# A change to a kernel

A Trainium2 kernel in Tile. Each change is traced through the code before it is run; then its result is given, and at the end why.

## The inputs

From the reference program:

~~~python
D_MODEL = 1024
BATCH = 1
SEQ = 1024
DEPTH = 1
PLE_DIM = 256
ATT_HEADS = 8
ATT_KV_HEADS = 2
HEAD_DIM = 64
ATT_WIDTH = ATT_HEADS * HEAD_DIM
KV_WIDTH = ATT_KV_HEADS * HEAD_DIM
WINDOW = 128
BLOCK_Q = 128
ROPE_THETA = 10000.0
RWKV_HEADS = 8
RWKV_HEAD = 64
RWKV_WIDTH = RWKV_HEADS * RWKV_HEAD
DECAY_LORA = 64
AAA_LORA = 64
GATE_LORA = 128
RWKV_GN_EPS = 64e-5
ATT_COLS = ATT_WIDTH + 2 * KV_WIDTH
SHIFT_COLS = 3 * RWKV_WIDTH + DECAY_LORA + AAA_LORA + GATE_LORA
GATE_COLS = 2 * D_MODEL
IN_WIDTH = ATT_COLS + SHIFT_COLS + GATE_COLS
N_GROUPS = 4
EXPERTS_PER_GROUP = 8
N_EXPERTS = N_GROUPS * EXPERTS_PER_GROUP
TOP_K = 2
D_EXPERT = 512
MOE_BLOCK = 256
NORM_EPS = 1e-6
NEG_INF = -1e30
kernel_name = "hybrid_swa_rwkv7_hiermoe_block"
~~~

The reference program's inputs, by name, type and shape:

~~~text
x: float32 [1, 1024, 1024]
p: float32 [1, 1, 1024, 256]
positions: int32 [1, 1024]
ln_mix: float32 [1, 1024]
w_in: float32 [1, 1024, 4608]
mu_shift: float32 [1, 1792]
w0: float32 [1, 512]
w_decay_up: float32 [1, 64, 512]
a0: float32 [1, 512]
w_aaa_up: float32 [1, 64, 512]
w_gate_up: float32 [1, 128, 512]
k_k: float32 [1, 512]
k_a: float32 [1, 512]
r_k: float32 [1, 512]
ln_x_w: float32 [1, 512]
ln_x_b: float32 [1, 512]
sinks: float32 [1, 8]
w_branch_att: float32 [1, 512, 1024]
w_branch_rwkv: float32 [1, 512, 1024]
w_out: float32 [1, 1024, 1024]
ln_moe: float32 [1, 1024]
w_group: float32 [1, 1024, 4]
b_group: float32 [1, 4]
w_expert: float32 [1, 1024, 32]
b_expert: float32 [1, 32]
w_gate_e: float32 [1, 32, 1024, 512]
w_up_e: float32 [1, 32, 1024, 512]
w_down_e: float32 [1, 32, 512, 1024]
ln_ple: float32 [1, 1024]
w_ple_gate: float32 [1, 1024, 1024]
w_ple_proj: float32 [1, 256, 1024]
ln_final: float32 [1024]
~~~

## The kernel

This version passes the check below. Parts that the changes do not touch are left out, as marked.

~~~python
import math
from contextlib import ExitStack, nullcontext
from itertools import chain
import concourse.bass as bass
import concourse.tile as tile
from concourse import mybir
from concourse._compat import with_exitstack
F32 = mybir.dt.float32
F32R = mybir.dt.float32r
I32 = mybir.dt.int32
U32 = mybir.dt.uint32
AF = mybir.ActivationFunctionType
ALU = mybir.AluOpType
AX = mybir.AxisListType
PSUM = bass.MemoryType.PSUM
DRAM = bass.MemoryType.DRAM
S = 1024
D = 1024
NT = 8
NE = 32
CAP = 88
KEEP = {"1": (29, 36, 36, 999), "0": (50, 999), "x": (0, 999)}
NOV = 24
NEC = 12
ROUTE_LAG = 7
F_FR, F_PR, F_CH, F_INV = 2, 1, 1, 2
DE = 512
NS = 2.0 ** 26
NEP = {"ep": 4, "eb": 5}
VEC = {}
# ... lines 31 to 33 left out
    VEC[_n] = slice(_o, _o + _c)
    _o += _c
NV = _o
CA = {}
# ... lines 38 to 42 left out
NCA = _o
CB = {}
# ... lines 45 to 49 left out
NCB = _o
def _splits(c, bits, n):
    out = []
    for _ in range(n):
        m, e = math.frexp(c)
        q = math.floor(m * (1 << bits))
        p = math.ldexp(q, e - bits)
        out.append(p)
        c -= p
    return out
class Kern:
    def __init__(self, tc, a):
        self.tc, self.nc, self.a = tc, tc.nc, a
    def mm(self, out, l, r, start=True, stop=True, skip=False):
        return self.nc.tensor.matmul(out, l, r, start=start, stop=stop, skip_group_check=skip)
    def tr(self, out, in_):
        k = in_.shape[0]
        return self.nc.tensor.transpose(out, in_, self.ident[:k, :k])
    def ptile(self, tag="w", bufs=None):
        return self.ps.tile([128, 512], F32, name="ps_" + tag, tag="py" if tag == "mm2" else tag, bufs=bufs or self.psb[tag])
    def blk(self, z, name, dt=F32):
        pool, n = self.big[z]
        return pool.tile([128, 4096], dt, name=name, tag="b" + z, bufs=n)
    def split_into(self, hi, lo, raw):
        self.nc.scalar.activation(hi, raw, AF.Copy)
        self.nc.vector.tensor_sub(lo, raw, hi.bitcast(F32))
    def split(self, raw, n, tag, bufs=2, eng=None):
        nc = self.nc
        shp = list(raw.shape)
        wh = self.wp.tile(shp, F32R, name=tag + "h", tag=tag + "h", bufs=bufs)
        wl = self.wp.tile(shp, F32R, name=tag + "l", tag=tag + "l", bufs=bufs)
        nc.scalar.activation(wh, raw, AF.Copy)
        (eng or nc.vector).tensor_tensor(wl, raw, wh.bitcast(F32), op=ALU.subtract)
        return wh, wl
    def stage_a_load(self, xp, ts):
        xs = []
        for t in ts:
            x = xp.tile([128, D], F32, name="x", bufs=8)
            self.nc.sync.dma_start(x, self.a["x"][t * 128:(t + 1) * 128, :])
            xs.append(x)
        return xs
    def stage_a(self, xp, xs, hh, hl, hf):
        nc = self.nc
        for x in xs:
# ... lines 94 to 96 left out
        sl = slice(hf * 512, hf * 512 + 512)
# ... lines 98 to 103 left out
        for k in range(8):
# ... lines 105 to 112 left out
            nc.vector.scalar_tensor_tensor(hl[k][:, sl], p, g, hh[k][:, sl].bitcast(F32),
                                           op0=ALU.mult, op1=ALU.subtract)
    def gemm_steps(self, p, wh, wl, hh, hl, hf, nk, k0=0, k1=None):
        sl = slice(hf * 512, hf * 512 + 512)
        for k in range(k0, k1 or nk):
            self.mm(p, wh[:, k, :], hh[k][:, sl], start=(k == 0), stop=False)
            self.mm(p, wh[:, k, :], hl[k][:, sl], start=False, stop=False)
            self.mm(p, wl[:, k, :], hh[k][:, sl], start=False, stop=(k == nk - 1))
            yield
    def chunk_gemm(self, wh, wl, hh, hl, hf, nk=8, tag="mm"):
        p = self.ptile(tag)
        for _ in self.gemm_steps(p, wh, wl, hh, hl, hf, nk):
            pass
        return p
    def w_cols(self, w, c0, n=128, nk=8):
        raw = self.wp.tile([128, 8, 128], F32, name="raw", tag="raw", bufs=2)
        v = raw[:, :nk, :n]
        self.nc.sync.dma_start(v, w.rearrange("(k p) n -> p k n", p=128)[:, :, c0:c0 + n])
        return v
    def w_chunks(self, w, c0, c1, nk=8):
        for c in range(c0 // 128, c1 // 128):
            wh, wl = self.split(self.w_cols(w, c * 128, nk=nk), 128, "w")
            yield c, wh, wl
    def stage_b_rwkv(self, hh, hl):
        nc = self.nc
        for c, wh, wl in self.w_chunks(self.a["w_in"], 768, 2560):
# ... lines 139 to 141 left out
            for hf in range(2):
                p = self.chunk_gemm(wh, wl, hh, hl, hf)
                t1 = self.ep.tile([128, 512], F32, name="t1", tag="ep", bufs=NEP["ep"])
# ... lines 145 to 154 left out
    def qkv_out(self, c, hf, p):
        t1 = self.ep.tile([128, 512], F32, name="t1", tag="ep", bufs=NEP["ep"])
        self.nc.scalar.activation(t1, p, AF.Copy)
        self.nc.sync.dma_start(self.qkvd[c, :, hf * 512:hf * 512 + 512], t1)
    def stage_b_qkv(self, hh, hl, c0):
        for c, wh, wl in self.w_chunks(self.a["w_in"], c0 * 128, 768):
            for hf in range(2):
                self.qkv_out(c, hf, self.chunk_gemm(wh, wl, hh, hl, hf))
    def stage_b_gates(self, hh, hl):
# ... lines 164 to 166 left out
        for c in range(20, 36):
# ... lines 168 to 172 left out
            for hf, k0, k1 in order:
# ... lines 174 to 178 left out
                t1 = self.ep.tile([128, 512], F32, name="t1", tag="ep", bufs=NEP["ep"])
# ... lines 180 to 182 left out
    def fill(self, n):
        for _ in range(n):
            next(self.filler, None)
    def rope_tables(self, pool):
        nc = self.nc
        MAGIC = 12582912.0
        n = 256
        pi = pool.tile([128, 8], I32, name="pos_i")
        nc.sync.dma_start(pi, self.a["positions"].rearrange("(t p) -> p t", p=128))
        pf = pool.tile([128, 8], F32, name="pos_f")
        nc.vector.tensor_copy(pf, pi)
        r = pool.tile([128, 8, 32], F32, name="rp_r")
        k = pool.tile([128, 8, 32], F32, name="rp_k")
        kh = pool.tile([128, 8, 32], F32, name="rp_kh")
# ... lines 197 to 216 left out
    def att_block(self, n, ap):
        nc = self.nc
        cs = self.cos_sin
        tok = slice(n * 128, n * 128 + 128)
        cos = cs[:, n, 0, :]
        def rope(p, nh, dst_add):
            v = p.rearrange("p (h s f) -> p h s f", h=nh, s=2)
            ra = ap.tile([128, 8, 2, 32], F32, name="ra", bufs=1)[:, :nh]
            rb = ap.tile([128, 8, 2, 32], F32, name="rb", bufs=1)[:, :nh]
            nc.vector.tensor_tensor(ra, v, cos[:, None, None, :].to_broadcast([128, nh, 2, 32]), op=ALU.mult)
            for s in range(2):
                nc.vector.tensor_tensor(rb[:, :, s, :], v[:, :, 1 - s, :],
                                        cs[:, n, 1 + s, None, :].to_broadcast([128, nh, 32]), op=ALU.mult)
            dst_add(ra, rb)
        qkv = ap.tile([128, 6, 128], F32, name="qkv", bufs=2)
# ... lines 232 to 235 left out
        qr = ap.tile([128, 512], F32, name="qr", bufs=1)
# ... lines 237 to 241 left out
        kr = ap.tile([128, 2, 2, 64], F32, name="kr", bufs=1)
        def kadd(ra, rb):
            f = lambda t: t.rearrange("p h s f -> p h (s f)")[:, :, None, :].to_broadcast([128, 2, 2, 64])
            nc.vector.tensor_add(kr, f(ra), f(rb))
        rope(pk[:, 0:128], 2, kadd)
        V = ap.tile([128, 128], F32, name="V", bufs=3)
# ... lines 248 to 251 left out
        qT = ap.tile([128, 4, 128], F32, name="qT", bufs=2)
# ... lines 253 to 256 left out
        kT = ap.tile([128, 2, 128], F32, name="kT", bufs=3)
# ... lines 258 to 261 left out
        sm = ap.tile([128, 4, 2, 256], F32, name="sm", bufs=1)
        mx = ap.tile([128, 8], F32, name="mx", bufs=2)
# ... lines 264 to 278 left out
        nm = ap.tile([128, 8], F32, name="nm", bufs=2)
        nc.vector.tensor_max(nm, mx, self.sinks)
        se = ap.tile([128, 8], F32, name="se", bufs=2)
# ... lines 282 to 284 left out
        den = ap.tile([128, 8], F32, name="den", bufs=2)
# ... lines 286 to 290 left out
        py = self.ptile("py")
# ... lines 292 to 294 left out
        for j in range(4):
# ... lines 296 to 300 left out
            PT = ap.tile([128, 512], F32, name="PT", bufs=2)
# ... lines 302 to 312 left out
        yT = ap.tile([128, 4, 128], F32, name="yT", bufs=1)
        nc.scalar.activation(yT.rearrange("p a b -> p (a b)"), py, AF.Copy)
        nc.sync.dma_start(self.yaT.rearrange("c p t -> p c t")[:, :, tok], yT)
    def rwkv_front(self, b, rp):
        nc = self.nc
        st = {}
        tok = slice(b * 128, b * 128 + 128)
        zr = rp.tile([128, 14, 128], F32, name="zr", bufs=1)
        nc.sync.dma_start(zr, self.zT.rearrange("c p t -> p c t")[:, :, tok])
        vs = rp.tile([128, 4, 2, 64], F32, name="vs", bufs=1)
# ... lines 323 to 327 left out
        f = lambda n: rp.tile([128, 4, 128], F32, name=n, tag="f", bufs=5)
        flat = lambda t: t.rearrange("p a b -> p (a b)")
        bc = lambda n: self.vec[:, VEC[n]][:, :, None].to_broadcast([128, 4, 128])
        xw = rp.tile([128, 128], F32, name="xw", bufs=1)
# ... lines 332 to 337 left out
        nc.scalar.activation(flat(sg), p, AF.Tanh, scale=0.5)
# ... lines 339 to 347 left out
        ex = rp.tile([128, 4, 2, 65], F32, name="ex", bufs=1)
        ei = rp.tile([128, 4, 2, 64], F32, name="ei", bufs=1)
        pv = pl.rearrange("p (a c t) -> p a c t", a=4, c=2)
        nc.scalar.activation(ex[:, :, :, 1:65], pv, AF.Exp)
        nc.scalar.activation(ei, pv, AF.Exp, scale=-1.0)
        nc.scalar.activation(ex[:, :, :, 0:1], ei[:, :, :, 63:64], AF.Copy)
        el = rp.tile([128, 4, 2, 1], F32, name="el", bufs=3)
# ... lines 355 to 360 left out
        nn = rp.tile([128, 8], F32, name="nn", bufs=2)
# ... lines 362 to 377 left out
        nc.scalar.activation(flat(na), flat(na), AF.Identity, scale=-0.5, bias=self.mhalf)
# ... lines 379 to 384 left out
        bk = rp.tile([128, 4, 2, 2, 64], F32, name="bk", bufs=1)
        stk = rp.tile([128, 4, 2, 2, 128], F32, name="stk", bufs=2)
# ... lines 387 to 400 left out
        bonus = rp.tile([128, 4, 128], F32, name="bonus", bufs=2)
        nc.vector.tensor_tensor(bonus, p.rearrange("p (a b) -> p a b", a=4), v, op=ALU.mult)
        st["bonus"] = bonus
        xg = rp.tile([128, 128], F32, name="xg", bufs=2)
# ... lines 405 to 408 left out
    def rwkv_pairs(self, b, st, rp):
        nc = self.nc
        bk, stk = st["bk"], st["stk"]
        ab = rp.tile([128, 2, 4, 128], F32, name="ab", bufs=2)
# ... lines 413 to 429 left out
        x = rp.tile([128, 2, 4, 64], F32, name="xd", tag="f", bufs=5)
        nc.vector.tensor_tensor(x, ab[:, :, :, 0:64], self.ca[:, CA["dm"]][:, None, None, :].to_broadcast([128, 2, 4, 64]),
                                op=ALU.mult)
        xc = rp.tile([128, 8, 16], F32, name="xc", bufs=1)
        nc.vector.tensor_reduce(xc, x.rearrange("p c j (q t) -> p (c j) t q", q=4), op=ALU.add, axis=AX.X)
        nc.sync.dma_start(dA.rearrange("cj p t -> p cj t"), xc)
        sa = rp.tile([64, 16, 16], F32, name="sa", bufs=1)
        nc.sync.dma_start(sa, dA.rearrange("cj (q s) t -> (cj q) s t", q=8))
        T = rp.tile([64, 2, 16, 16], F32, name="T16", bufs=1)
        tmp = rp.tile([64, 128], F32, name="sub", bufs=1)
# ... lines 440 to 449 left out
        dc = rp.tile([128, 16, 16], F32, name="dc", bufs=1)
        nc.sync.dma_start(dc, dT.rearrange("z cj p t -> p (z cj) t"))
        st["dc"] = dc
    def rwkv_tokmajor(self, b, st, rp):
# ... lines 454 to 456 left out
        for c in range(2):
# ... lines 458 to 460 left out
            t = rp.tile([128, 4, 128], F32, name="bkt", bufs=3)
# ... lines 462 to 464 left out
        svu = [rp.tile([128, 4, 2, 64], F32, name="svu", bufs=4) for _ in range(2)]
# ... lines 466 to 473 left out
    def rwkv_inverse(self, b, st, rp):
# ... lines 475 to 480 left out
        n = lambda name: rp.tile(shp, F32, name=name, tag="td", bufs=4)
# ... lines 482 to 493 left out
        for i in range(3):
# ... lines 495 to 498 left out
            x = n("x") if i < 2 else rp.tile(shp, F32, name="tt", bufs=2)
# ... lines 500 to 502 left out
    def rwkv_chunk(self, b, c, st, nxt, rp):
# ... lines 504 to 506 left out
            st["py"] = [self.ptile("py") for _ in range(2)]
# ... lines 508 to 522 left out
        zs = rp.tile([128, 4, 64], F32, name="zs", bufs=2)
# ... lines 524 to 531 left out
        if not last:
# ... lines 533 to 538 left out
            fc = rp.tile([128, 4, 1], F32, name="fc", bufs=2)
            nc.gpsimd.tensor_tensor(fc, el[:, :, c], eln, op=ALU.mult)
            tmp = rp.tile([128, 4, 64], F32, name="tmp", bufs=2)
# ... lines 542 to 549 left out
    def rwkv_out(self, b, st, rp):
        nc = self.nc
        fy = [p[:, :256].rearrange("p (a v) -> p a v", a=4) for p in st["py"]]
        g = lambda n: rp.tile([128, 4, 128], F32, name=n, tag="g", bufs=2)
        st8 = rp.tile([128, 8], F32, name="st8", bufs=2)
# ... lines 555 to 563 left out
        vr = rp.tile([128, 8], F32, name="vr", bufs=2)
# ... lines 565 to 584 left out
        st = sts[b]
# ... lines 586 to 597 left out
    def rwkv_first(self, sts, rp):
        st = sts[0] = self.rwkv_front(0, rp)
        self.rwkv_pairs(0, st, rp)
        self.rwkv_tokmajor(0, st, rp)
        self.rwkv_inverse(0, st, rp)
    def mixer_consts(self, cp):
        nc, a = self.nc, self.a
        self.ca = cp.tile([128, NCA], F32, name="ca")
        self.ident = cp.tile([128, 128], F32, name="ident")
        nc.sync.dma_start(self.ident, a["ca"][:, CA["ident"]])
        self.omu = cp.tile([128, 14], F32, name="omu")
        self.zlast = cp.tile([128, 14], F32, name="zlast")
        self.ha0 = cp.tile([128, 4], F32, name="ha0")
        self.nka = cp.tile([128, 4], F32, name="nka")
        self.omka = cp.tile([128, 4], F32, name="omka")
        self.wdw0 = cp.tile([128, 512], F32, name="wdw0")
        self.wa = cp.tile([128, 512], F32, name="wa")
        self.wg = cp.tile([128, 512], F32, name="wg")
        self.rkb = cp.tile([128, 4, 128], F32, name="rkb")
        self.sinks = cp.tile([128, 8], F32, name="sinks")
        self.sm = cp.tile([128, 4, 64], F32, name="s_master")
        self.one = cp.tile([128, 1], F32, name="one")
        nc.vector.memset(self.one, 1.0)
        self.mhalf = cp.tile([128, 1], F32, name="mhalf")
# ... lines 622 to 637 left out
    def common(self, ctx):
        nc, tc = self.nc, self.tc
        gp = ctx.enter_context(tc.tile_pool(name="glob", bufs=1))
        self.gp = gp
        self.vec = gp.tile([128, NV], F32, name="vec")
        nc.sync.dma_start(self.vec, self.a["vec"])
        self.eps6 = gp.tile([128, 1], F32, name="eps6")
        nc.vector.memset(self.eps6, 1e-6)
        self.epsg = gp.tile([128, 1], F32, name="epsg")
        nc.vector.memset(self.epsg, 64e-5)
        dp = ctx.enter_context(tc.tile_pool(name="dram", bufs=1, space=DRAM))
        self.zT = dp.tile([14, 128, S], F32, name="zT")
        self.qkvd = dp.tile([6, 128, S], F32, name="qkvd")
        self.dA = [dp.tile([8, 128, 16], F32, name=f"dA{i}") for i in range(2)]
        self.dT = [dp.tile([2, 8, 128, 16], F32, name=f"dT{i}") for i in range(2)]
        self.gT = dp.tile([16, 128, S], F32, name="gT")
        self.yaT = dp.tile([4, 128, S], F32, name="yaT")
        self.yrT = dp.tile([4, 128, S], F32, name="yrT")
        self.mA = dp.tile([8, 128, S], F32, name="mA")
        self.x2d = dp.tile([S, D], F32, name="x2d")
        self.h2d = dp.tile([S, D], F32, name="h2d")
        self.yb = dp.tile([2 * S, D], F32, name="yb")
        self.ovt = dp.tile([NOV * CAP, 4], F32, name="ovt")
        self.ps = ctx.enter_context(tc.tile_pool(name="ps", bufs=1, space=PSUM))
        self.psb = {"mm": 2, "w": 2, "c": 2, "py": 2, "mm2": 2}
    def mixer(self):
        tc, nc = self.tc, self.nc
        R = dict(side="right")
        self.c_w = ExitStack()
        self.wp = self.c_w.enter_context(tc.tile_pool(name="wp", bufs=1, **R))
        self.ep = self.c_w.enter_context(tc.tile_pool(name="ep", bufs=1, **R))
        c_m = ExitStack()
        self.mixer_consts(c_m.enter_context(tc.tile_pool(name="mc", bufs=1, **R)))
        hb = [self.blk("0", f"h{i}", F32R) for i in range(4)]
        hh, hl = ([hb[k // 4 * 2 + i][:, (k % 4) * S:(k % 4 + 1) * S] for k in range(8)] for i in range(2))
        with tc.tile_pool(name="xp", bufs=1) as xp:
# ... lines 674 to 683 left out
        with tc.tile_pool(name="qk", bufs=1) as ap:
            self.stage_b_qkv(hh, hl, 2)
            self.cos_sin = ap.tile([128, 8, 3, 32], F32, name="cos_sin")
# ... lines 687 to 691 left out
        with tc.tile_pool(name="rp", bufs=1) as rp:
# ... lines 693 to 699 left out
    def lazy(f):
        yield from f()
    def load_y(self, z, src, name, pool):
        hi, lo = self.blk(z, name + "h", F32R), self.blk(z, name + "l", F32R)
        y = tuple([t[:, c * S:c * S + S] for c in range(4)] for t in (hi, lo))
        for h in range(2):
            for c in range(4):
                sl = slice(c * S + h * 512, c * S + h * 512 + 512)
                t = pool.tile([128, 512], F32, name="ysp", tag="ep", bufs=NEP[pool.name])
                self.nc.sync.dma_start(t, src[c, :, h * 512:h * 512 + 512])
                self.split_into(hi[:, sl], lo[:, sl], t)
            yield y
    def branch_w(self, name, c2):
        raw = self.wp.tile([128, 4, 256], F32, name="raw", tag="raw", bufs=2)
        self.nc.sync.dma_start(raw, self.a[name].rearrange("(k p) n -> p k n", p=128)[:, :, c2 * 256:c2 * 256 + 256])
        return self.split(raw, 256, "w")
    def branch(self, name, y, br, emit, tags, pool, w=None):
# ... lines 717 to 719 left out
        for c2 in range(4):
            (wh, wl), w = w, self.branch_w(name, c2 + 1) if c2 < 3 else None
            for i in range(2):
                c = 2 * c2 + i
                cs = slice(i * 128, i * 128 + 128)
                for h in range(2):
                    g = pool.tile([128, 512], F32, name="g", tag="ep", bufs=NEP[pool.name])
# ... lines 727 to 731 left out
    def branch_a(self):
        for y in self.load_y("0", self.yaT, "ya", self.ep):
            pass
        def emit(c, h, g, p):
            self.nc.vector.tensor_tensor(g, g, p, op=ALU.mult)
            self.nc.sync.dma_start(self.mA[c, :, h * 512:h * 512 + 512], g)
        yield from self.branch("w_branch_att", y, 0, emit, ("mm",), self.ep)
    def branch_b(self, eb):
        ly = self.load_y("1", self.yrT, "yb", eb)
        next(ly)
        for _ in self.filler:
# ... lines 743 to 747 left out
        def emit(c, h, g, p):
            ma = self.ep.tile([128, 512], F32, name="ma", tag="ep", bufs=NEP["ep"])
            nc.sync.dma_start(ma, self.mA[c, :, h * 512:h * 512 + 512])
            nc.vector.tensor_tensor(g, g, p, op=ALU.mult)
            nc.vector.tensor_add(g, g, ma)
            for q in range(2):
                sl = slice(c * 256, c * 256 + 256)
                self.split_into(self.mhi[2 * h + q][:, sl], self.mlo[2 * h + q][:, sl], g[:, q * 256:q * 256 + 256])
        for _ in self.branch("w_branch_rwkv", y, 1, emit, ("mm", "c"), eb):
            pass
    def load_wo(self):
        v = self.a["w_out"].rearrange("(k p) n -> p k n", p=128)
        w = []
        for n, z in enumerate("02"):
            lo, hi = self.blk(z, f"wol{n}", F32R), self.blk(z, f"woh{n}", F32R)
            for k in range(0, 8, 2):
                sl = slice(k * 512, k * 512 + 1024)
                raw = self.wp.tile([128, 2, 512], F32, name="raw", tag="raw", bufs=2)
                self.nc.sync.dma_start(raw, v[:, k:k + 2, n * 512:n * 512 + 512])
                self.split_into(hi[:, sl], lo[:, sl], raw.rearrange("p k n -> p (k n)"))
            w.append([[t[:, k * 512:k * 512 + 512] for k in range(8)] for t in (hi, lo)])
        return w
    def mean_sq(self, pool, x, tag):
        jk = pool.tile([128, D], F32, name="jk", tag="jk", bufs=1)
        m = pool.tile([128, 1], F32, name=tag + "m", tag=tag + "m", bufs=4)
        self.nc.scalar.activation(jk, x, AF.Square, accum_out=m)
        return m
    def rsqrt1(self, pool, m, tag, f=1.0):
        V = self.nc.vector
        r = pool.tile([128, 1], F32, name=tag + "r", tag=tag + "r", bufs=2)
        s = pool.tile([128, 1], F32, name=tag + "s", tag=tag + "s", bufs=2)
# ... lines 779 to 787 left out
    def rsqrt(self, pool, m, tag, bufs=2):
        nc = self.nc
        shp = list(m.shape)
        r = pool.tile(shp, F32, name=tag + "r", tag=tag + "r", bufs=bufs)
        s = pool.tile(shp, F32, name=tag + "s", tag=tag + "s", bufs=bufs)
# ... lines 793 to 795 left out
        for _ in range(3):
# ... lines 797 to 800 left out
    def w_out(self, pool, w, rt):
        nc, a = self.nc, self.a
        tags = ("mm", "c")
        self.logits = self.ptile("py")
        sq = [pool.tile([128, 2], F32, name=f"x2q{i}") for i in range(NT)]
        xs = [[None, None] for _ in range(NT)]
        side = []
        def run():
            for g in list(side):
                if next(g, None) is None:
                    side.remove(g)
        for s in range(2 * NT):
            n, i = s // NT, s % NT
            (wh, wl), tok, sl = w[n], slice(i * 128, i * 128 + 128), slice(n * 512, n * 512 + 512)
            x = xs[i][n] = pool.tile([128, 512], F32, name="x2", bufs=10)
# ... lines 816 to 825 left out
            jk = pool.tile([128, 512], F32, name="jk", tag="h2", bufs=3)
# ... lines 827 to 832 left out
    def route_consts(self, pool, keep):
        nc, a = self.nc, self.a
        self.cb = pool.tile([128, NCB], F32, name="cb")
        nc.sync.dma_start(self.cb, a["cb"])
        self.lnm = pool.tile([128, D], F32, name="lnm")
        nc.sync.dma_start(self.lnm, a["ln_moe"][None, :].to_broadcast([128, D]))
        self.wr = pool.tile([128, 8, 36], F32, name="wr")
# ... lines 840 to 843 left out
        self.br = pool.tile([128, 36], F32, name="br")
        nc.sync.dma_start(self.br[:, 0:4], a["b_group"][None, :].to_broadcast([128, 4]))
        nc.sync.dma_start(self.br[:, 4:36], a["b_expert"][None, :].to_broadcast([128, 32]))
        self.M = keep.tile([128, NT, 2, 32], F32, name="M")
        self.pk = keep.tile([128, NT, 2], F32, name="pk")
        self.C = pool.tile([128, NT + 1, 32], F32, name="C")
        nc.vector.memset(self.C[:, 0], 0.0)
        self.val = keep.tile([128, NT, 2, 4], F32, name="val")
        nc.vector.memset(self.val, 0.0)
        tok = self.cb[:, CB["tok"]]
# ... lines 854 to 856 left out
        self.jrow = keep.tile([128, NOV], F32, name="jrow")
        nc.vector.tensor_copy(self.jrow, self.cb[:, CB["jrow"]])
        self.slots = self.ptile("py")
    def route_norm(self, pool, i, xs, sq):
        nc, V = self.nc, self.nc.vector
        m = pool.tile([128, 1], F32, name="rmm", bufs=2)
        V.tensor_add(m, sq[:, 0:1], sq[:, 1:2])
        r = self.rsqrt1(pool, m, "rm")
        for n in range(2):
            sl = slice(n * 512, n * 512 + 512)
            h = pool.tile([128, 512], F32, name="h2", tag="h2", bufs=3)
            nc.scalar.activation(h, xs[n], AF.Copy, scale=r)
            nc.gpsimd.tensor_tensor(h, h, self.lnm[:, sl], op=ALU.mult)
            nc.sync.dma_start(self.h2d[i * 128:i * 128 + 128, sl], h)
        return r
    def route_logits(self, pool, rt, i, x, r, q):
# ... lines 873 to 877 left out
        hT = pool.tile([128, 4, 128], F32, name="h2T", bufs=2)
# ... lines 879 to 888 left out
    def route_tile(self, rt, i, r, pl):
        nc, V, cb = self.nc, self.nc.vector, self.cb
        cnt = [0]
        def t(*shape):
            cnt[0] += 1
            return rt.tile([128] + list(shape), F32, name=f"ro{cnt[0]}", bufs=2)
        L = t(36)
        V.scalar_tensor_tensor(L, pl, r, self.br, op0=ALU.mult, op1=ALU.add)
        def first_max(oh, src, n):
            mx, v, vm = t(1), t(n), t(1)
            V.tensor_reduce(mx, src, op=ALU.max, axis=AX.X)
            V.scalar_tensor_tensor(v, src, mx, cb[:, CB[f"desc{n}"]], op0=ALU.is_equal, op1=ALU.mult)
            V.tensor_reduce(vm, v, op=ALU.max, axis=AX.X)
            V.tensor_scalar(oh, v, vm, None, op0=ALU.is_equal)
            return mx
        G, EL = L[:, 0:4], L[:, 4:36].rearrange("p (g e) -> p g e", g=4)
# ... lines 905 to 915 left out
        M = self.M[:, i]
# ... lines 917 to 920 left out
        for _ in range(ROUTE_LAG):
# ... lines 922 to 943 left out
        for k in range(2):
            so = rt.tile([128, CAP], F32, name="so", bufs=3)
# ... lines 946 to 948 left out
    def route(self, pool, keep):
        nc, V, cb = self.nc, self.nc.vector, self.cb
        cnt = [0]
        def t(*shape):
            cnt[0] += 1
            return pool.tile([128] + list(shape), F32, name=f"rf{cnt[0]}")
        BIG = 1e6
        tt, tmp = t(96)[:CAP], t(64)[:CAP]
        self.gidx0 = keep.tile([128, 3], I32, name="gidx0")[:CAP]
        V.tensor_scalar(self.gidx0, self.slots[:CAP, 32:35], -1.0, 0.0, op0=ALU.add, op1=ALU.max)
        V.tensor_copy(tt, self.slots[:CAP, :96])
        idx = keep.tile([128, 64], I32, name="idx")[:CAP]
# ... lines 961 to 963 left out
        self.sw = keep.tile([128, 32], F32, name="sw")[:CAP]
# ... lines 965 to 971 left out
        self.nb = keep.tile([128, 32], F32, name="nb")
        V.tensor_reduce(self.nb, cmp, op=ALU.add, axis=AX.X)
        V.tensor_reduce(n, self.nb, op=ALU.add, axis=AX.X)
        self.nover = keep.tile([128, 1], I32, name="nover")
        V.tensor_copy(self.nover, n)
    def overflow_tables(self, mo, ov):
        V = self.nc.vector
        self.ej = ov.tile([128, NOV], I32, name="ej")
        self.ovi = ov.tile([128, 2 * NT], I32, name="ovi")
        nt = [0, None]
        def t(*shape):
            n = math.prod(shape)
            if nt[1] is None or nt[0] + n > D:
                nt[:] = 0, mo.tile([128, D], F32, name="ovt", tag="y", bufs=3)
            v = nt[1][:, nt[0]:nt[0] + n]
            nt[0] += n
            return v.rearrange("p (a b) -> p a b", a=shape[0]) if len(shape) == 2 else v
        BIG = 1e6
# ... lines 990 to 1010 left out
    def xt(self, mo, n):
        return mo.tile([128, 1024], F32R, name=n, tag=n, bufs=2)
    def gather(self, xg, gidx):
        self.nc.gpsimd.indirect_dma_start(out=xg, out_offset=None, in_=self.h2d[:, :],
                                          in_offset=bass.IndirectOffsetOnAxis(ap=gidx, axis=0),
                                          bounds_check=S - 1, oob_is_err=False)
    def expert_rows(self, mo, xg):
        nc = self.nc
        xh = self.xt(mo, "xh")[:, :8 * CAP].rearrange("p (k t) -> p k t", k=8)
        xl = self.xt(mo, "xl")[:, :8 * CAP].rearrange("p (k t) -> p k t", k=8)
        for q in range(2):
            p = self.ptile("c")
            for k in range(4):
                c = (4 * q + k) * 128
                self.tr(p[:, k * CAP:(k + 1) * CAP], xg[:, c:c + 128])
            f = lambda t: t[:, 4 * q:4 * q + 4, :].rearrange("p a b -> p (a b)")
            p = p[:, :4 * CAP]
            nc.scalar.activation(f(xh), p, AF.Copy)
            nc.vector.tensor_sub(f(xl), p, f(xh).bitcast(F32))
        return xh, xl
    def expert_raw(self, w, z):
        n = w.shape[1]
        raw = self.blk(z, "mraw").rearrange("p (k n) -> p k n", n=n)
        v = w.rearrange("(k p) n -> p k n", p=128)
        h = v.shape[1] // 2
        for q in range(2):
            self.rawdma = self.nc.sync.dma_start(raw[:, q * h:q * h + h, :], v[:, q * h:q * h + h, :])
        return [raw]
    def pieces(self, mo, raw, n):
        nc = self.nc
        st = 1024 // n
        src = (r[:, k0:k0 + st, :] for r in raw for k0 in range(0, r.shape[1], st))
        for k0, r in enumerate(src):
            wh = mo.tile([128, st, n], F32R, name="wh", tag="mwh", bufs=3)
            wl = mo.tile([128, st, n], F32R, name="wl", tag="mwl", bufs=3)
            nc.scalar.activation(wh, r, AF.Copy)
            self.wlins = nc.vector.tensor_sub(wl, r, wh.bitcast(F32))
            for i in range(st):
                yield k0 * st + i, wh[:, i, :], wl[:, i, :]
    def expert_in(self, mo, x, w):
        xh, xl = x
        p = self.ptile("mm")[:CAP]
        for k, wh, wl in self.pieces(mo, w, DE):
            self.mm(p, xh[:, k, :], wh, start=(k == 0), stop=False)
            self.mm(p, xh[:, k, :], wl, start=False, stop=False)
            self.mm(p, xl[:, k, :], wh, start=False, stop=(k == 7))
        return p
    def expert_gate(self, mo, x, w):
        p = self.expert_in(mo, x, w)
        sg = mo.tile([CAP, DE], F32, name="sg", bufs=2)
        self.nc.scalar.activation(sg, p, AF.Silu)
        return sg
    def expert_up(self, mo, x, w, sg):
        p = self.expert_in(mo, x, w)
        self.nc.vector.tensor_tensor(sg, sg, p, op=ALU.mult)
    def expert_down(self, mo, sg, w, sidx, sw):
        nc = self.nc
        p = self.ptile("w")
        for k in range(4):
            self.tr(p[:, k * CAP:(k + 1) * CAP], sg[:, k * 128:(k + 1) * 128])
        p = p[:, :4 * CAP]
        hh = mo.tile([128, 4, CAP], F32R, name="hh", bufs=2)
        hl = mo.tile([128, 4, CAP], F32R, name="hl", bufs=2)
        fl = lambda t: t.rearrange("p a b -> p (a b)")
        nc.scalar.activation(fl(hh), p, AF.Copy)
        nc.vector.tensor_sub(fl(hl), p, fl(hh).bitcast(F32))
        pd = [self.ptile("py")[:CAP] for _ in range(2)]
        for k, wh, wl in self.pieces(mo, w, D):
            for n in range(2):
                sl = slice(n * 512, n * 512 + 512)
                self.mm(pd[n], hh[:, k, :], wh[:, sl], start=(k == 0), stop=False)
                self.mm(pd[n], hh[:, k, :], wl[:, sl], start=False, stop=False)
                self.mm(pd[n], hl[:, k, :], wh[:, sl], start=False, stop=(k == 3))
        y = mo.tile([128, D], F32, name="y", tag="y", bufs=3)[:CAP]
        nc.scalar.activation(y[:, 0:512], pd[0], AF.Copy, scale=sw)
        nc.vector.tensor_scalar(y[:, 512:1024], pd[1], sw, None, op0=ALU.mult)
        nc.gpsimd.indirect_dma_start(out=self.yb[:, :], out_offset=bass.IndirectOffsetOnAxis(ap=sidx, axis=0),
                                     in_=y, in_offset=None, bounds_check=2 * S - 1, oob_is_err=False)
    def overflow(self, mo, ov):
        nc, tc, a = self.nc, self.tc, self.a
        val = self.val.rearrange("p t k q -> p (t k) q")
        nov = nc.values_load(self.nover[0:1, 0:1], min_val=0, max_val=NOV - 1)
        with tc.If(nov > 0):
            self.overflow_tables(mo, ov)
            xg = mo.tile([128, D], F32, name="ovxg", tag="y", bufs=3)[:CAP]
            nc.vector.memset(xg, 0.0)
            init = mo.tile([CAP, NOV, 4], F32, name="ovinit", tag="y", bufs=3)
            nc.vector.memset(init, 1e6)
            nc.sync.dma_start(self.ovt.rearrange("(j p) q -> p j q", p=CAP), init)
            for i in range(2 * NT):
                nc.gpsimd.indirect_dma_start(
                    out=self.ovt[:, :], out_offset=bass.IndirectOffsetOnAxis(ap=self.ovi[:, i:i + 1], axis=0),
                    in_=val[:, i, :], in_offset=None, bounds_check=NOV * CAP - 1, oob_is_err=False)
            with tc.For_i(0, nov) as j:
                tab = ov.tile([CAP, 4], F32, name="ovtab")
                nc.sync.dma_start(tab, self.ovt[bass.ds(j * CAP, CAP), :])
                ti = ov.tile([CAP, 4], I32, name="ovti")
                nc.vector.tensor_scalar(ti, tab, -1.0, None, op0=ALU.add)
                ev = nc.sync.value_load(self.ej[0:1, bass.ds(j, 1)], min_val=0, max_val=NE - 1)
                def raw(n):
                    w = a[n][bass.ds(ev, 1)].rearrange("a k n -> (a k) n")
                    v = w.rearrange("(k p) n -> p k n", p=128)
                    st = 1024 // v.shape[2]
                    for k in range(0, v.shape[1], st):
                        t = mo.tile([128, 1024], F32, name="ovraw", tag="y", bufs=3).rearrange("p (k n) -> p k n", k=st)
                        nc.sync.dma_start(t, v[:, k:k + st, :])
                        yield t
                self.gather(xg, ti[:, 1:2])
                x = self.expert_rows(mo, xg)
                sg = self.expert_gate(mo, x, raw("w_gate_e"))
                self.expert_up(mo, x, raw("w_up_e"), sg)
                self.expert_down(mo, sg, raw("w_down_e"), ti[:, 0:1], tab[:, 2:3])
    def moe(self, mo, keep):
        nc, tc, a = self.nc, self.tc, self.a
        wg, wu, wd = (a[n] for n in ("w_gate_e", "w_up_e", "w_down_e"))
        order = [wg[0]]
        for e in range(NE):
            order += [wu[e]] + ([wg[e + 1]] if e + 1 < NE else []) + [wd[e]]
        raws = [(self.expert_raw(w, z), z) for w, z in zip(order, "1110000x")]
        n, free = [8, 0], {"0": 0, "1": 0, "x": 0}
        def raw():
            r, z = raws.pop(0)
            n[1] += 1
            if n[1] > KEEP[z][free[z]]:
                free[z] += 1
            elif n[0] < len(order):
                raws.append((self.expert_raw(order[n[0]], z), z))
                n[0] += 1
            return r
        ple = self.ple_in()
        last = [0]
        def step(e):
            if free["1"] > 0 and (last[0] < 1 or e >= last[0] + 3) and (free["1"] > 2 or last[0] == 0):
                if last[0] == 0:
                    last[0] = e
                next(ple, None)
        xgs = [t[:CAP] for t in self.xgs]
        def gath(e):
            if e < NE:
                self.gather(xgs[e % 3], (self.gidx0 if e < 3 else self.gidx)[:, e:e + 1])
        for e in range(3):
            gath(e)
        with tc.tile_pool(name="ov", bufs=1) as ov:
            self.overflow(mo, ov)
        x = self.expert_rows(mo, xgs[0])
        gath(3)
        sg = self.expert_gate(mo, x, raw())
        for e in range(NE):
            self.expert_up(mo, x, raw(), sg)
            step(e)
            if e + 1 < NE:
                x = self.expert_rows(mo, xgs[(e + 1) % 3])
                gath(e + 4)
                nsg = self.expert_gate(mo, x, raw())
            self.expert_down(mo, sg, raw(), self.sidx[:, e:e + 1], self.sw[:, e:e + 1])
            sg = nsg
            if e % 3 == 0:
                step(e)
        for _ in ple:
            pass
    def ple_in(self):
        nc, a = self.nc, self.a
        raw = self.blk("1", "ppr")
        wr, pr = raw[:, 0:2048].rearrange("p (k n) -> p k n", k=2), raw[:, 2048:4096].rearrange("p (t n) -> p t n", t=8)
        nc.sync.dma_start(wr, a["w_ple_proj"].rearrange("(k p) n -> p k n", p=128))
        nc.sync.dma_start(pr, a["p"].rearrange("(t p) n -> p t n", p=128))
        yield
        wb, pb = self.blk("1", "wpp", F32R), self.blk("1", "pT", F32R)
        hi, lo, th, tl = (t[:, i * 2048:i * 2048 + 2048] for t in (wb, pb) for i in range(2))
        for k in range(2):
            sl = slice(k * D, k * D + D)
            self.split_into(hi[:, sl], lo[:, sl], wr[:, k, :])
        yield
        for hf in range(2):
            for k in range(2):
# ... lines 1186 to 1188 left out
                sl = slice(k * S + hf * 512, k * S + hf * 512 + 512)
                nc.scalar.activation(th[:, sl], p, AF.Copy)
                nc.vector.tensor_sub(tl[:, sl], p, th[:, sl].bitcast(F32))
            yield
        self.ple = th, tl, hi, lo
        self.pps = []
        for i in range(NT):
            if i % 4 == 0:
                ob = self.blk("10"[i // 4], "ppo")
            self.pps.append(ob[:, i % 4 * D:i % 4 * D + D])
            for n in range(2):
                self.ple_proj(i, n)
                yield
    def ple_proj(self, i, n):
        th, tl, wh, wl = self.ple
        p = self.ptile("c")
        for k in range(2):
            t = slice(k * S + i * 128, k * S + i * 128 + 128)
            w = slice(k * D + n * 512, k * D + n * 512 + 512)
            self.mm(p, th[:, t], wh[:, w], start=(k == 0), stop=False)
            self.mm(p, th[:, t], wl[:, w], start=False, stop=False)
            self.mm(p, tl[:, t], wh[:, w], start=False, stop=(k == 1))
        self.nc.scalar.activation(self.pps[i][:, n * 512:n * 512 + 512], p, AF.Copy, scale=0.5)
    def tail_x(self, pool, mo, i):
        nc = self.nc
        tok = slice(i * 128, i * 128 + 128)
        m = pool.tile([128, 2], F32, name="rpm2", bufs=3)
        x = self.xgs[i % 6] if i % 6 < 3 else mo.tile([128, D], F32, name="x3", tag="mwh", bufs=3)
        nc.sync.dma_start(x, self.x2d[tok, :])
        for q in range(2):
            sl = slice(q * 512, q * 512 + 512)
            y = mo.tile([128, 2, 512], F32, name="yin", tag="mwl", bufs=3)
            nc.sync.dma_start(y, self.yb.rearrange("(t k) d -> t k d", k=2)[tok, :, sl])
            for k in range(2):
                nc.vector.tensor_add(x[:, sl], x[:, sl], y[:, k])
            nc.scalar.activation(y[:, 0], x[:, sl], AF.Square, accum_out=m[:, q:q + 1])
        return x, m
    def tail_front(self, pool, mo, x, m):
        nc = self.nc
        th, tl = self.xt(mo, "xh"), self.xt(mo, "xl")
        for q in range(2):
            sl = slice(q * 512, q * 512 + 512)
            p = self.ptile("w")
            for k in range(4):
                c = (4 * q + k) * 128
                self.tr(p[:, k * 128:(k + 1) * 128], x[:, c:c + 128])
            nc.scalar.activation(th[:, sl], p, AF.Copy)
            nc.vector.tensor_sub(tl[:, sl], p, th[:, sl].bitcast(F32))
        ms = pool.tile([128, 1], F32, name="rpm", bufs=2)
        nc.vector.tensor_add(ms, m[:, 0:1], m[:, 1:2])
        return x, th, tl, self.rsqrt1(pool, ms, "rp", 4.0)
    def tail_back(self, pool, mo, i, lnf, xt, pp, out):
        nc = self.nc
        tok = slice(i * 128, i * 128 + 128)
        x, th, tl, r = xt
        last = i == NT - 1
        m = pool.tile([128, 3], F32, name="rfm2", bufs=2)
# ... lines 1246 to 1248 left out
        for n, (c0, w, tag) in enumerate(parts):
            sl = slice(c0, c0 + w)
            p = self.ptile(tag)[:, :w]
            for j, (k, wh, wl) in enumerate(self.pg):
                ks = slice(k * 128, k * 128 + 128)
                self.mm(p, th[:, ks], wh[:, sl], start=(j == 0), stop=False)
                self.mm(p, th[:, ks], wl[:, sl], start=False, stop=False)
                self.mm(p, tl[:, ks], wh[:, sl], start=False, stop=(j == 7))
            sg = mo.tile([128, 512], F32, name="psg", tag="sg", bufs=2)[:, :w]
            nc.scalar.activation(sg, p, AF.Tanh, scale=r)
            nc.vector.scalar_tensor_tensor(sg, sg, 1.0, pp[:, sl], op0=ALU.add, op1=ALU.mult)
            nc.vector.tensor_add(x[:, sl], x[:, sl], sg)
            nc.scalar.activation(sg, x[:, sl], AF.Square, accum_out=m[:, n:n + 1])
            if last:
                (nc.gpsimd if n == 2 else nc.vector).tensor_tensor(x[:, sl], x[:, sl], lnf[:, sl], op=ALU.mult)
            if n == 1:
                ms = pool.tile([128, 1], F32, name="rfm", bufs=2)
# ... lines 1266 to 1268 left out
        if last:
            nc.vector.scalar_tensor_tensor(ms, m[:, 2:3], NS / D, ms, op0=ALU.mult, op1=ALU.add)
        r = self.rsqrt1(pool, ms, "rf", None if last else 1.0)
        if last:
            nc.scalar.activation(x[:, :512], x[:, :512], AF.Copy, scale=r)
            nc.vector.tensor_scalar(x[:, 512:], x[:, 512:], r, None, op0=ALU.mult)
            for sl in (slice(0, 512), slice(512, D)):
                nc.sync.dma_start(out[tok, sl], x[:, sl])
        else:
            nc.vector.scalar_tensor_tensor(x, x, r, lnf, op0=ALU.mult, op1=ALU.mult)
            nc.sync.dma_start(out[tok, :], x)
    def load_pg(self, mo):
        nc = self.nc
        v = self.a["w_ple_gate"].rearrange("(k p) n -> p k n", p=128)
        self.pg = []
        raws = {}
        st = self.blk("x", "pgr")
        KS = range(8)
        def load(n):
            raws[n] = st[:, n % 4 * D:n % 4 * D + D]
            nc.sync.dma_start(raws[n], v[:, KS[n], :])
        with self.tc.issue_after(self.rawdma.ins):
            for n in range(4):
                load(n)
        for n, k in enumerate(KS):
            if n % 4 == 0:
                hi, lo = (self.blk("10"[n // 4], f"pg{c}{k}", F32R) for c in "hl")
            sl = slice(n % 4 * D, n % 4 * D + D)
            g = self.vec[:, VEC["ln_ple"]][:, k:k + 1]
            nc.scalar.activation(hi[:, sl], raws[n], AF.Copy, scale=g)
            with self.tc.issue_after(self.wlins.ins):
                nc.vector.scalar_tensor_tensor(lo[:, sl], raws[n], g, hi[:, sl].bitcast(F32),
                                               op0=ALU.mult, op1=ALU.subtract)
            if n < 4:
                load(n + 4)
            self.pg.append((k, hi[:, sl], lo[:, sl]))
    def tail(self, pool, mo, out):
        nc, a = self.nc, self.a
        self.load_pg(mo)
        lnf = mo.tile([128, D], F32, name="lnf", tag="y", bufs=3)
        xs = {0: self.tail_x(pool, mo, 0)}
        nc.sync.dma_start(lnf, a["ln_final"][None, :].to_broadcast([128, D]))
        fr = {0: self.tail_front(pool, mo, *xs.pop(0))}
        xs[1] = self.tail_x(pool, mo, 1)
        for i in range(NT):
            if i + 2 < NT:
                xs[i + 2] = self.tail_x(pool, mo, i + 2)
            if i + 1 < NT:
                fr[i + 1] = self.tail_front(pool, mo, *xs.pop(i + 1))
            self.tail_back(pool, mo, i, lnf, fr.pop(i), self.pps[i], out)
    def run(self, out):
        tc = self.tc
        with ExitStack() as ctx:
            self.common(ctx)
            self.big = {"0": (ctx.enter_context(tc.tile_pool(name="big0", bufs=1, side="right")), 4)}
            self.mixer()
            self.post_mixer(out)
    def post_mixer(self, out):
        tc, nc = self.tc, self.nc
        with ExitStack() as ctx:
            keep = ctx.enter_context(tc.tile_pool(name="keep", bufs=1))
            self.big["1"] = (ctx.enter_context(tc.tile_pool(name="big1", bufs=1)), 3)
            with tc.tile_pool(name="big2", bufs=1) as b2:
                self.big["2"] = (b2, 3)
                with tc.tile_pool(name="eb", bufs=1) as eb:
# ... lines 1334 to 1337 left out
                rt = c_rt.enter_context(tc.tile_pool(name="rt", bufs=1, side="right"))
                self.route_consts(rt, keep)
                self.ident = keep.tile([128, 128], F32, name="identk")
                nc.vector.tensor_copy(self.ident, self.cb[:, CB["ident"]])
                with tc.tile_pool(name="op", bufs=1, side="right") as op:
                    self.w_out(op, w, rt)
            self.big["x"] = ctx.enter_context(tc.tile_pool(name="bigx", bufs=1)), 1
            xp = ctx.enter_context(tc.tile_pool(name="xgp", bufs=1))
            self.xgs = [xp.tile([128, D], F32, name=f"xg{i}") for i in range(3)]
            with tc.tile_pool(name="ro", bufs=1, side="right") as ro:
                self.route(ro, keep)
            c_rt.close()
            mo = ctx.enter_context(tc.tile_pool(name="mo", bufs=1, side="right"))
            self.moe(mo, keep)
            with tc.tile_pool(name="tail", bufs=1) as tp:
# ... lines 1353 to 1368 left out
    same = (p[:, None] // 64) == (p[None] // 64)
# ... lines 1370 to 1405 left out
INS = ["x", "p", "positions", "vec", "ca", "cb", "w_in", "w0", "w_decay_up", "w_aaa_up", "w_gate_up", "sinks",
       "w_branch_att", "w_branch_rwkv", "w_out", "ln_moe", "w_group", "b_group", "w_expert", "b_expert",
       "w_gate_e", "w_up_e", "w_down_e", "w_ple_gate", "w_ple_proj", "ln_final"]
def hybrid_layer_kernel(tc, a, out):
    Kern(tc, a).run(out)
def kernel(**inputs):
# ... lines 1412 to 1417 left out
    aps = {n: nc.dram_tensor(f"in_{n}_dram", h[n].shape, mybir.dt.from_np(h[n].dtype), kind="ExternalInput").ap()
           for n in INS}
    out = nc.dram_tensor("out_0_dram", (1, S, D), F32, kind="ExternalOutput").ap()
# ... lines 1421 to 1425 left out
~~~

## The check

Each version is built for the chip and then run in the instruction-level simulator with its race detector on. The run must end, and the outputs must be finite and agree with the reference within bounds. A version can fail by a data race, a semaphore race, a deadlock, NaN or inf, wrong values, a read of memory that it has not written, or a refusal by the build. The simulator fills memory that was never written with NaN and refuses most reads of bytes that still belong to an earlier tile. Tile gives a tile its slot at its first write; tiles of one tag take their slots in the order in which the code first writes them, while other ready work may be reordered; a deadlock over slots is found when the kernel is built.

## Change 1, to the kernel above

~~~diff
--- before.py
+++ after.py
@@ -1044,7 +1044,7 @@
             wh = mo.tile([128, st, n], F32R, name="wh", tag="mwh", bufs=3)
             wl = mo.tile([128, st, n], F32R, name="wl", tag="mwl", bufs=3)
             nc.scalar.activation(wh, r, AF.Copy)
-            self.wlins = nc.vector.tensor_sub(wl, r, wh.bitcast(F32))
+            nc.vector.tensor_sub(wl, r, wh.bitcast(F32))
             for i in range(st):
                 yield k0 * st + i, wh[:, i, :], wl[:, i, :]
     def expert_in(self, mo, x, w):
@@ -1126,12 +1126,14 @@
         order = [wg[0]]
         for e in range(NE):
             order += [wu[e]] + ([wg[e + 1]] if e + 1 < NE else []) + [wd[e]]
-        raws = [(self.expert_raw(w, z), z) for w, z in zip(order, "1110000x")]
-        n, free = [8, 0], {"0": 0, "1": 0, "x": 0}
+        raws = [(self.expert_raw(w, z), z) for w, z in zip(order[:3] + order[4:9], "1110000x")]
+        n, free = [9, 0], {"0": 0, "1": 0, "x": 0}
         def raw():
             r, z = raws.pop(0)
             n[1] += 1
-            if n[1] > KEEP[z][free[z]]:
+            if not z:
+                pass
+            elif n[1] > KEEP[z][free[z]]:
                 free[z] += 1
             elif n[0] < len(order):
                 raws.append((self.expert_raw(order[n[0]], z), z))
@@ -1148,10 +1150,14 @@
         def gath(e):
             if e < NE:
                 self.gather(xgs[e % 3], (self.gidx0 if e < 3 else self.gidx)[:, e:e + 1])
-        for e in range(3):
+        for e in range(2):
             gath(e)
         with tc.tile_pool(name="ov", bufs=1) as ov:
             self.overflow(mo, ov)
+        late = [mo.tile([128, D], F32, name="lraw", tag="y", bufs=3) for _ in range(3)] + self.xgs[2:]
+        for k, t in enumerate(late):
+            nc.sync.dma_start(t, order[3][k * 128:k * 128 + 128, :])
+        raws.insert(3, ([t.rearrange("p (k n) -> p k n", k=1) for t in late], None))
         x = self.expert_rows(mo, xgs[0])
         gath(3)
         sg = self.expert_gate(mo, x, raw())
@@ -1164,6 +1170,8 @@
                 nsg = self.expert_gate(mo, x, raw())
             self.expert_down(mo, sg, raw(), self.sidx[:, e:e + 1], self.sw[:, e:e + 1])
             sg = nsg
+            if e == 0:
+                gath(2)
             if e % 3 == 0:
                 step(e)
         for _ in ple:
@@ -1213,12 +1221,13 @@
         nc = self.nc
         tok = slice(i * 128, i * 128 + 128)
         m = pool.tile([128, 2], F32, name="rpm2", bufs=3)
-        x = self.xgs[i % 6] if i % 6 < 3 else mo.tile([128, D], F32, name="x3", tag="mwh", bufs=3)
-        nc.sync.dma_start(x, self.x2d[tok, :])
+        x = self.xgs[i % 6 - 3] if i % 6 >= 3 else mo.tile([128, D], F32, name="x3", tag="mwh", bufs=3)
+        with self.tc.issue_after(self.yin.ins) if i else nullcontext():
+            nc.sync.dma_start(x, self.x2d[tok, :])
         for q in range(2):
             sl = slice(q * 512, q * 512 + 512)
             y = mo.tile([128, 2, 512], F32, name="yin", tag="mwl", bufs=3)
-            nc.sync.dma_start(y, self.yb.rearrange("(t k) d -> t k d", k=2)[tok, :, sl])
+            self.yin = nc.sync.dma_start(y, self.yb.rearrange("(t k) d -> t k d", k=2)[tok, :, sl])
             for k in range(2):
                 nc.vector.tensor_add(x[:, sl], x[:, sl], y[:, k])
             nc.scalar.activation(y[:, 0], x[:, sl], AF.Square, accum_out=m[:, q:q + 1])
@@ -1281,32 +1290,30 @@
         nc = self.nc
         v = self.a["w_ple_gate"].rearrange("(k p) n -> p k n", p=128)
         self.pg = []
-        raws = {}
         st = self.blk("x", "pgr")
-        KS = range(8)
-        def load(n):
-            raws[n] = st[:, n % 4 * D:n % 4 * D + D]
-            nc.sync.dma_start(raws[n], v[:, KS[n], :])
-        with self.tc.issue_after(self.rawdma.ins):
-            for n in range(4):
-                load(n)
-        for n, k in enumerate(KS):
-            if n % 4 == 0:
-                hi, lo = (self.blk("10"[n // 4], f"pg{c}{k}", F32R) for c in "hl")
-            sl = slice(n % 4 * D, n % 4 * D + D)
-            g = self.vec[:, VEC["ln_ple"]][:, k:k + 1]
-            nc.scalar.activation(hi[:, sl], raws[n], AF.Copy, scale=g)
-            with self.tc.issue_after(self.wlins.ins):
-                nc.vector.scalar_tensor_tensor(lo[:, sl], raws[n], g, hi[:, sl].bitcast(F32),
+        raws = [st[:, n * D:n * D + D] for n in range(4)] + self.xgs + [mo.tile([128, D], F32, name="pgr7", tag="y", bufs=3)]
+        prev = self.rawdma
+        for k0, k1 in ((0, 6), (6, 8)):
+            with self.tc.issue_after(prev.ins):
+                for k in range(k0, k1):
+                    nc.sync.dma_start(raws[k], v[:, k, :])
+            for k in range(k0, k1):
+                if k % 4 == 0:
+                    hi, lo = (self.blk("10"[k // 4], f"pg{c}{k}", F32R) for c in "hl")
+                sl = slice(k % 4 * D, k % 4 * D + D)
+                g = self.vec[:, VEC["ln_ple"]][:, k:k + 1]
+                nc.scalar.activation(hi[:, sl], raws[k], AF.Copy, scale=g)
+                nc.vector.scalar_tensor_tensor(lo[:, sl], raws[k], g, hi[:, sl].bitcast(F32),
                                                op0=ALU.mult, op1=ALU.subtract)
-            if n < 4:
-                load(n + 4)
-            self.pg.append((k, hi[:, sl], lo[:, sl]))
+                self.pg.append((k, hi[:, sl], lo[:, sl]))
+            prev = yield
     def tail(self, pool, mo, out):
         nc, a = self.nc, self.a
-        self.load_pg(mo)
+        pg = self.load_pg(mo)
+        next(pg)
         lnf = mo.tile([128, D], F32, name="lnf", tag="y", bufs=3)
         xs = {0: self.tail_x(pool, mo, 0)}
+        pg.send(self.yin)
         nc.sync.dma_start(lnf, a["ln_final"][None, :].to_broadcast([128, D]))
         fr = {0: self.tail_front(pool, mo, *xs.pop(0))}
         xs[1] = self.tail_x(pool, mo, 1)
~~~

### Trace

1. Hunks in order.
   - `pieces`: `self.wlins` is no longer stored.
   - `moe` preload: eight blocks are `order[:3] + order[4:9]`; `n` starts at 9; `raw()` gets a branch for `z` None.
   - `moe` start: two early gathers; three tag "y" tiles and `xgs[2]` receive `order[3]` in quarters, inserted at index 3.
   - `moe` loop: `gath(2)` after `expert_down` of e = 0.
   - `tail_x`: `x` takes mwh for i%6 < 3 and `xgs` otherwise; the `x` DMA is queued after the previous `yin`.
   - `load_pg`: becomes a generator in two parts (k 0-5, 6-7), raw data in `st`, the three `xgs` and `pgr7` (tag "y").
   - `tail`: drives it by `next` and `send`.

2. Weight order. `order` = wg0, wu0, wg1, wd0, wu1, wg2, wd1, wu2, wg3, wd2, ... so `order[3]` is wd0. The preload holds indices 0,1,2,4,5,6,7,8 in zones 1,1,1,0,0,0,0,x. The insert at 3 restores 0 to 8, before the first kernel-level `raw()`. Consumption is gate0, up0, gate1, down0, up1, gate2, down1, the same sequence. Refills append `order[9]` onward. The right weights reach each call.

3. Can the list run dry? There are 96 pops and 87 refills needed. Pops that never refill are None, x, three of zone 1 and one of zone 0: six, leaving 90 able to refill. The list shrinks from 9 to 3 and `n[0]` stops at 96. It does not run dry.

4. Does the shifted count free blocks at a bad time for `ple_in`? Pops are 1-3 zone 1, 4 None, 5-8 zone 0, 9 x, 10-12 zone 1, 13-16 zone 0, then 17-19, 24-26, 31-33 zone 1. Pop 31 > 29 frees the first zone-1 block; it is down of e = 9 (3·9+4). The closing `step(9)` writes `ppr`. Pops 38 and 39 > 36 free the other two: up 12 and gate 13, both in e = 12. The first `step(12)` sees `free["1"]` = 2 and does nothing; the second sees 3 and allocates `wpp` and `pT`. Zone-0 pop 51 > 50, gate 17 in e = 16, frees one block.
   The second `ppo` asks for zone 0 at i = 4. The advances run e = 13, 14 for the halves, 15 twice, 16, 17, 18 twice, 19, 20 for i = 0 to 3, then e = 21. That is after e = 16. The first `ppo` takes the zone-1 slot of `ppr`, whose readers precede it. No slot cycle arises here.

5. Late down weights. Each `lraw` is [128, 1024], and `order[3][k * 128:k * 128 + 128, :]` has that shape; wd0 has 512 rows, so four tiles cover it. In `pieces`, n = 1024 gives st = 1 and each r is [128, 1, 1024], matching `wh`. The yielded index k0 is 0 to 3, and row k·128+p matches "(k p) n -> p k n" for whole blocks. Every byte read is written by a DMA of all 128 partitions.

6. Does holding all three "y" slots deadlock? The overflow block uses tag "y" too, but its tiles come earlier in code and lie within the `tc.If`. The next "y" write after the late tiles is `y` in `expert_down` of e = 0, which reads `pd`; `pd` is complete only after ACT and DVE have read all four pieces. Those reads release the slots without needing `y`. The wait goes one way.

7. `xgs[2]`: is the old use disturbed? Old expert 2 rows were gathered early; now the first write is the late DMA. Trip e = 0 reads rows from `xgs[1]`, gathers expert 4 into `xgs[1]`, runs down0 reading `xgs[2]`, then `gath(2)`. Trip e = 1 reads `xgs[2]` and then gathers expert 5 there. `gath(2)` uses `gidx0[:, 2:3]`, which exists (three columns) and is clamped by `op1=ALU.max` with 0.0, so all 88 rows are overwritten. The gather against ACT and DVE reads is a WAR on the same tile, which Tile tracks by access history. Expert 3 uses `xgs[0]` before `gath(2)` in code, a different buffer.

8. Final reuse of `xgs`. Last gathers are 29 in `xgs[2]`, 30 in `xgs[0]`, 31 in `xgs[1]`, all read by `expert_rows` in code before `load_pg`. Raw k = 4, 5, 6 go to `xgs[0]`, `[1]`, `[2]`; each is a DMA write ordered after those reads by tracked WAR. `tail_x` uses them at i = 3, 4, 5, issued in loop trips 1, 2, 3, after both parts of `load_pg`. The x DMA therefore follows the hi and lo reads. No later i takes an `xgs`: 6 and 7 give 0 and 1, the mwh side.

9. mwh rotation: x tiles i = 0, 1, 2, then 6 and 7, three slots of 4 KiB each, equal to `wh`. i = 6 is opened at loop trip 4, after `tail_back` of 0, and 7 at trip 5, after `tail_back` of 1. Each waits for a finished output DMA, not for itself.

10. Generator protocol. `next(pg)` runs k 0-5 and stops at `prev = yield`. `tail_x(0)` sets `self.yin`; `send` runs k 6-7 and stops at the second yield, so no StopIteration. `hi` and `lo` from k = 4 remain the locals for k = 6, 7. `self.pg` holds eight entries in order before the first `tail_back`.

11. Do the issue edges form a cycle? x(i+1) follows yin(i) on the sync queue; yin(i) needs an mwl slot freed by earlier squares, which need earlier x only. Raw 6 and 7 follow yin(0), which waits for scatters into `yb`. `pgr7` is written before `lnf`; for their slots both wait only on expert y tiles already scattered. `nullcontext` covers i = 0, where `self.yin` does not yet exist, and the name is imported. All edges run forward in code order.

12. Removed edge on DVE after `wlins`: it is only an issue order; the lo operation still depends on raw and hi. No printed line reads `wlins` any more. Part of zone-0 `hi`, `lo` at k = 4: zone 0 holds one `ppo` and three last raws, released by the experts' reads, leaving room for two.

13. Operands: F32 tiles to F32R through ACT and DVE in SBUF as in the other split lines; the DMAs are plain F32 on sync. No pool grows. Omitted lines of `moe`, `ple_in` (three transposing lines) and `tail_back` do not decide anything found.

14. No fault was reached. The riskiest access is the late DMA into `xgs[2]` followed by `gath(2)`; the placement after `self.expert_down` at `if e == 0` closes it, with the tracked WAR. The slot timing of `ppo` is second, closed by pop 51 falling in e = 16. The forecast is a pass.

Verdict before the run: it passes the check (chance of passing: 90 in 100).

### Result

The version passed the check.

## Why change 1 passed

A near version deadlocked:

~~~text
DeadlockException: Deadlock detected!
Tile mraw_9872 (needed by I-9873, InstDMACopy from kernel.py::1037) is waiting for a slot of tag 'b1' of pool 'big1' (bufs=3); all of that tag's slots are held by mraw_9505, mraw_9508, mraw_9511.
Tile mraw_10085 (needed by I-10086, InstDMACopy from kernel.py::1037) is waiting for a slot of tag 'b0' of pool 'big0' (bufs=4); all of that tag's slots are held by mraw_9514, mraw_9517, mraw_9520, mraw_9523.
Tile ovt_9566 (needed by I-9563, BassTileConditionalBlock from kernel.py::1093) is waiting for a slot of tag 'y' of pool 'mo' (bufs=3); all of that tag's slots are held by lraw_9538, lraw_9539, lraw_9540.
[cut]
~~~

From that version to this one:

~~~diff
--- before.py
+++ after.py
@@ -1151,12 +1151,12 @@
             if e < NE:
                 self.gather(xgs[e % 3], (self.gidx0 if e < 3 else self.gidx)[:, e:e + 1])
-        for e in range(3):
+        for e in range(2):
             gath(e)
-        late = [mo.tile([128, 1, D], F32, name="lraw", tag=t, bufs=b) for t, b in (("y", 3), ("y", 3), ("y", 3), ("xh", 2))]
-        for k, t in enumerate(late):
-            nc.gpsimd.dma_start(t[:, 0, :], order[3][k * 128:k * 128 + 128, :])
-        raws.insert(3, (late, None))
         with tc.tile_pool(name="ov", bufs=1) as ov:
             self.overflow(mo, ov)
+        late = [mo.tile([128, D], F32, name="lraw", tag="y", bufs=3) for _ in range(3)] + self.xgs[2:]
+        for k, t in enumerate(late):
+            nc.sync.dma_start(t, order[3][k * 128:k * 128 + 128, :])
+        raws.insert(3, ([t.rearrange("p (k n) -> p k n", k=1) for t in late], None))
         x = self.expert_rows(mo, xgs[0])
         gath(3)
@@ -1171,4 +1171,6 @@
             self.expert_down(mo, sg, raw(), self.sidx[:, e:e + 1], self.sw[:, e:e + 1])
             sg = nsg
+            if e == 0:
+                gath(2)
             if e % 3 == 0:
                 step(e)
~~~

The easiest place to break was the three slots of tag "y", which `overflow` and the late weight tiles share. The near version wrote its `late` tiles, three of tag "y" and one of tag "xh", before `self.overflow(mo, ov)`. Its message shows the result: `ovt_9566`, needed by the conditional block, waits for a "y" slot, and all three are held by `lraw_9538`, `lraw_9539` and `lraw_9540`.

Those tiles are read only by `expert_down` of e = 0, which stands after the block in code. The block is scheduled as one unit and itself writes tags that those reads need, such as "mwh". That this closes the cycle is likely; the message names only the slot wait. The waits of `mraw_9872` and `mraw_10085` on "b1" and "b0" are likely consequences, since the held blocks are also read after it.

The rule, as the section on the check states it, is that tiles of one tag are first written in code order. The passing version puts `late` after `overflow`, so the block takes and returns its "y" slots first. Afterwards the next "y" write is `y` in `expert_down`, which comes after all four late quarters have been read. The fourth quarter moved to `xgs[2]`, so `gath(2)` had to wait until after that `expert_down`.

On a chip. No chip run of this version is shown, and a pass in the simulator leaves that open.

The trace in hindsight. The forecast was right. Step 6 decided it: it asked whether three held "y" slots could deadlock, noted that the overflow tiles come earlier in code, and found the one-way wait to `y`. The near version's message confirms that this order matters. Step 14 ranked the `xgs[2]` reuse first and the `ppo` slots second and did not name the "y" slots, though the near run broke on them.

One detail of step 13 is false: it speaks of omitted lines of `moe`, but `moe` is printed whole; nothing rested on that. No other false step was found. The pop counts recompute: 31, 38, 39 and 51 free blocks, and six of 96 pops do not refill for their zone or key.

The pass settles, in the build and simulator, the doubts about slots, the `xgs[2]` reuse and the issue edges. Step 13 set aside the left-out lines of `ple_in` and `tail_back` without resting on them.

To carry over. When a prefetch fills every slot of a tag that a conditional block also writes, check that its first writes come after the block in code if its readers do, and that the next tile of the tag needs those readers and not the reverse.
